# A change to a kernel

A Trainium2 kernel in raw Bass. Each change is traced through the code before it is run; then its result is given, and at the end why.

## The inputs

From the reference program:

~~~python
D_MODEL = 2048
BATCH = 1
SEQ = 256
DEPTH = 1
HEAD_DIM = 128
SB_HEADS = 8
DSA_HEADS = 8
IDX_HEADS = 16
IDX_DIM = 64
TOPK_MAX = 256
D_FF = 5632
CONV_WIDTH = 3
Q_BLOCK = 128
ROPE_THETA = 10000.0
NORM_EPS = 1e-6
N_MOD = 6
SB_WIDTH = SB_HEADS * HEAD_DIM
DSA_WIDTH = DSA_HEADS * HEAD_DIM
IDX_Q_WIDTH = IDX_HEADS * IDX_DIM
IN_SPLIT_SIZES = (SB_WIDTH, SB_WIDTH, SB_WIDTH, DSA_WIDTH, DSA_WIDTH, DSA_WIDTH,
                  IDX_Q_WIDTH, IDX_DIM, IDX_HEADS, D_MODEL, D_MODEL)
IN_WIDTH = 3 * SB_WIDTH + 3 * DSA_WIDTH + IDX_Q_WIDTH + IDX_DIM + IDX_HEADS + 2 * D_MODEL
N_META = 16
CONV_W = D_MODEL // 2
N_CONV_GROUPS = 16
CONV_K = 3
RWKV_W = D_MODEL // 2
HEAD_N = 64
N_RWKV_HEADS = RWKV_W // HEAD_N
DECAY_LORA = 96
AAA_LORA = 96
GATE_LORA = 256
FFN_K = 3
RMS_EPS = 1e-6
GN_EPS = 64e-5
DECAY_SCALE = math.exp(-0.5)
CONV_COLS = 3 * CONV_W
RWKV_COLS = 3 * RWKV_W + DECAY_LORA + AAA_LORA + GATE_LORA
IN_COLS = CONV_COLS + RWKV_COLS
def setup_inputs(seed=0):
    out = dict(first_inputs(seed))
    for name, value in second_inputs(seed + 1).items():
        if name != "x":
            out[name + "_2"] = value
    return out
def setup_inputs(seed=0):
    import zlib
    import numpy as np
    out = dict(_drawn_inputs(seed))
    spreads = {}
    factors = {'conv_b': 4.674,
     'w_decay_up_2': 8.0,
     'a_up_2': 3.4,
     'k_k_2': 8.0,
     'ln_x_w_2': 2.995,
     'ln_x_b_2': 7.735}
    for name, (base, spread) in spreads.items():
        noise = np.random.default_rng([zlib.crc32(name.encode()), seed]).standard_normal(out[name].shape)
        drawn = base * np.exp(spread * noise) if base else spread * noise
        out[name] = jnp.asarray(drawn.astype(out[name].dtype))
    for name, factor in factors.items():
        out[name] = (out[name] * factor).astype(out[name].dtype)
    return out
~~~

## The kernel

This version passes the check below. Parts that the changes do not touch are left out, as marked.

~~~python
import math
from contextlib import ExitStack
import numpy as np
import concourse.bass as bass
from concourse import mybir
F32 = mybir.dt.float32
F32R = mybir.dt.float32r
I32 = mybir.dt.int32
ACT = mybir.ActivationFunctionType
ALU = mybir.AluOpType
AX = mybir.AxisListType.X
P = 128
D = 2048
WORK = 18432
KD = D // P
T = 256
META = 16
# ... lines 18 to 26 left out
SLOT = KH * UNIT
NSLOT = 4
LATE = 512
NLATE = 4 * D // LATE
# ... lines 31 to 46 left out
KW = W // P
# ... lines 48 to 64 left out
CONSTS = [("ident", P), ("tri", P), ("heads", P), ("past", 384), ("seen", 384), ("invf", 2), ("sign", 2),
          ("strict", L), ("incl", L), ("first", L)] + [(f"level{b}", L) for b in LEVELS]
STREAM = [("ada", 1, 32, 4, 1), ("sb", 4, 6, 3, 1), ("ki", 1, 2, 2, 3), ("qi", 1, 8, 4, 1), ("dsa", 4, 6, 3, 1),
          ("merge", 8, 6, 3, 1), ("wo", 4, 4, 4, 1), ("up", 11, 8, 4, 1), ("down", 11, 4, 4, 1),
          ("conv2", 4, 6, 3, 1), ("rkv", 3, 8, 4, 1), ("lora", 1, 4, 4, 2),
          ("mix2", 2, 8, 4, 1), ("up2", 11, 8, 4, 1), ("down2", 11, 4, 4, 1)]
PLAN = {p[0]: p for p in STREAM}
# ... lines 72 to 79 left out
    count, before = [0] * NSLOT, {}
    for name, iters, units, slots, dmas in STREAM:
        before[name] = list(count)
# ... lines 83 to 86 left out
    count, before = 0, {}
# ... lines 88 to 94 left out
def first(i):
    return isinstance(i, int) and i == 0
class Steps:
    def __init__(self, eng, sem):
        self.eng, self.sem, self.base, self.i, self.per, self.n = eng, sem, 0, 0, 0, 0
    def begin(self, i, per=None):
        if first(i) or (per is not None and self.per == 0):
            self.base, self.n = self.base + self.n, 0
        if first(i) and per is None:
            self.i, self.per = 0, 0
        else:
            self.i, self.per = i, self.n if per is None else per
        self.n = 0
    def end(self):
        assert self.per == 0 or self.n == self.per, (self.n, self.per)
    def leave(self, count):
        self.base, self.i, self.per, self.n = self.base + count * self.per, 0, 0, 0
    def mark(self, ins):
        self.n += 1
        ins.then_inc(self.sem, 1)
    def wait(self):
        self.eng.wait_ge(self.sem, self.base + self.i * self.per + self.n)
# ... lines 117 to 131 left out
def build(nc, A, out):
    before, unit0 = landed_before(), units_before()
    with ExitStack() as ctx:
# ... lines 135 to 141 left out
        def sem(name):
            return ctx.enter_context(nc.semaphore(name))
        bank = ctx.enter_context(nc.psum_tensor("bank", [P, 8, 512], F32))
        ring = sb("ring", [P, NSLOT, SLOT])
        whi_at = cursor[0]
        whi = sb("whi", [P, 2, SLOT], F32R)
        wlo = sb("wlo", [P, 2, SLOT], F32R)
# ... lines 149 to 155 left out
        fT = sb("fT", [P, KD, NT], at=hhi_at)
# ... lines 157 to 170 left out
        late_ring = sb("late_ring", [P, NSLOT, LATE], at=xhi_at)
# ... lines 172 to 186 left out
        def const(name):
            lo, hi = cw[name]
            return consts[:, lo:hi]
# ... lines 190 to 201 left out
            return views
        def tile(t, i):
            return t[:, i, :] if isinstance(i, int) else t[:, bass.ds(i, 1), :].rearrange("p a n -> p (a n)")
        def weights(slot, k, n):
            return ring[:, slot, 0:k * n].rearrange("p (k n) -> p k n", k=k)
        def parts(u, k, n):
            return tuple(w[:, u % 2, 0:k * n].rearrange("p (k n) -> p k n", k=k) for w in (whi, wlo))
        params_in, consts_in, pos_in = sem("params_in"), sem("consts_in"), sem("pos_in")
        x_loaded = sem("x_loaded")
        landed = [sem(f"landed{s}") for s in range(NSLOT)]
        hi_done, lo_done, used = sem("hi_done"), sem("lo_done"), sem("used")
        x_hi, x_lo = sem("x_hi"), sem("x_lo")
        tile_done = sem("tile_done")
        h_scaled, h_hi, h_lo = sem("h_scaled"), sem("h_hi"), sem("h_lo")
        y_hi, y_lo = sem("y_hi"), sem("y_lo")
        ada_used, ada_summed = sem("ada_used"), sem("ada_summed")
        late_landed = [sem(f"late_landed{n}") for n in range(NSLOT)]
        late_used, late_summed = sem("late_used"), sem("late_summed")
        lora_landed, gate_landed = sem("lora_landed"), sem("gate_landed")
        phase_done = sem("phase_done")
        act_step, dve_step, pool_step = sem("act_step"), sem("dve_step"), sem("pool_step")
        ones_set = sem("ones_set")
        stored = sem("stored")
        squared, summed, rooted, normed, shifted = (sem(n) for n in ("squared", "summed", "rooted", "normed", "shifted"))
        z_done, s_done, o_done, zm_done, sp_done, l_done, d_done, w_done = (
            sem(n) for n in ("z_done", "s_done", "o_done", "zm_done", "sp_done", "l_done", "d_done", "w_done"))
        q_read, k_read, v_read, q2_read, k2_read, v2_read = (
            sem(n) for n in ("q_read", "k_read", "v_read", "q2_read", "k2_read", "v2_read"))
        angle_done, sines, dots_done, relu_done, relu_used = (
# ... lines 231 to 236 stand in the diff
        meta_loaded = sem("meta_loaded")
        b_copied, x_read = sem("b_copied"), sem("x_read")
        c_copied, own_done, lora_ready, tap2_done, silu2_done = (
            sem(n) for n in ("c_copied", "own_done", "lora_ready", "tap2_done", "silu2_done"))
        kk_squared, kk_summed, kk_floored, kk_rooted = (sem(n) for n in ("kk_squared", "kk_summed", "kk_floored", "kk_rooted"))
        cum_done, exps_done, feat_done, n_raw, g0_done, t0_raw, t0_ready, nm_ready, w1_raw, w1_ready, tg_raw, tg_ready = (
            sem(n) for n in ("cum_done", "exps_done", "feat_done", "n_raw", "g0_done", "t0_raw", "t0_ready", "nm_ready",
                             "w1_raw", "w1_ready", "tg_raw", "tg_ready"))
        task_done, tok_read, mat_read, x_raw, x_ready, u_raw, u_ready, h_raw, h_ready, y_raw, pair_done = (
            sem(n) for n in ("task_done", "tok_read", "mat_read", "x_raw", "x_ready", "u_raw", "u_ready", "h_raw", "h_ready",
                             "y_raw", "pair_done"))
        mean_raw, centred, y_squared, var_raw, var_read, gate_tiles = (
            sem(n) for n in ("mean_raw", "centred", "y_squared", "var_raw", "var_read", "gate_tiles"))
        loraup_tiles, loraup_evac = sem("loraup_tiles"), sem("loraup_evac")
        evac = {n: sem(f"{n}_evac") for n, *_ in STREAM}
        def arrived(eng, phase, u, i):
            _, _, units, slots, dmas = PLAN[phase]
            n = 16 * dmas
            eng.wait_ge(landed[u % slots], before[phase][u % slots] + n * (u // slots + 1) + i * (n * (units // slots)))
        def multiplied(eng, phase, u, i):
            eng.wait_ge(used, twice(phase, u, i) + 2)
        def twice(phase, u, i):
            return i * (2 * PLAN[phase][2]) + 2 * (unit0[phase] + u)
        def half_of(t, u, h, n):
            return t[:, u % 2, h * SLOT // 2:(h * SLOT + n) // 2]
        def round_unit(phase, u, i, n=SLOT):
            arrived(nc.scalar, phase, u, i)
            for h in range(2):
                if unit0[phase] or u >= 2 or not isinstance(i, int) or i:
                    nc.scalar.wait_ge(used, twice(phase, u, i) + (h - 3))
                nc.scalar.activation(half_of(whi, u, h, n), ring[:, u % PLAN[phase][3], h * n // 2:(h + 1) * n // 2], ACT.Copy)\
                    .then_inc(hi_done, 1)
        def rest_unit(phase, u, i, n=SLOT):
            for h in range(2):
                nc.vector.wait_ge(hi_done, twice(phase, u, i) + (h + 1))
                nc.vector.tensor_tensor(half_of(wlo, u, h, n), ring[:, u % PLAN[phase][3], h * n // 2:(h + 1) * n // 2],
                                        half_of(whi, u, h, n).bitcast(F32), ALU.subtract).then_inc(lo_done, 1)
        def is_split(pe, phase, u, h, i):
            pe.wait_ge(lo_done, twice(phase, u, i) + (h + 1))
        KI_N = KH * 144
        def ahead(split, phase, i, last):
            for u in range(2):
                if last:
                    if phase in AFTER:
# ... lines 281 to 286 stand in the diff
            xunit0[name] = n_x
            n_x += PLAN[name][1] * PLAN[name][2]
        def x_number(phase, u, i):
            return i * PLAN[phase][2] + (xunit0[phase] + u)
        def x_buf(t, u, n):
            return t[:, u % 2, 0:n]
        def round_x(phase, u, i, srcs):
            if isinstance(i, int) and i == 0 and u < 2:
                pass
            else:
                nc.scalar.wait_ge(used, twice(phase, u, i) - 2)
            at = 0
            for src in srcs:
                n = src.shape[-1]
                last = nc.scalar.activation(xhi[:, u % 2, at:at + n], src, ACT.Copy)
                at += n
            last.then_inc(x_hi, 1)
        def rest_x(phase, u, i, srcs):
            nc.vector.wait_ge(x_hi, x_number(phase, u, i) + 1)
            at = 0
            for src in srcs:
                n = src.shape[-1]
                last = nc.vector.tensor_tensor(xlo[:, u % 2, at:at + n], src, xhi[:, u % 2, at:at + n].bitcast(F32), ALU.subtract)
                at += n
            last.then_inc(x_lo, 1)
        def threefold(out_ap, a, b, start, stop):
            kw = dict(skip_group_check=True)
            nc.tensor.matmul(out_ap, a[0], b[0], start=start, stop=False, **kw)
            nc.tensor.matmul(out_ap, a[0], b[1], start=False, stop=False, **kw)
            return nc.tensor.matmul(out_ap, a[1], b[0], start=False, stop=stop, **kw)
# ... lines 317 to 335 left out
        late_acc = work[:, WORK - LATE:WORK]
        acc = work[:, 0:2 * D].rearrange("p (b n) -> p b n", b=2)
        past, seen = const("past"), const("seen")
        gates_at = 2 * 8 * T + KD * T + 2 * KD * T
        gates = work[:, gates_at:gates_at + 4 * T].rearrange("p (a t) -> p a t", a=4)
        assert gates_at + 4 * T <= WORK - LATE
# ... lines 342 to 350 left out
        temp8, temp8b = fT[:, 0:KW, :], fT[:, KW:KD, :]
        def pair_tiles(par):
            t = (fT, other)[par]
# ... lines 354 to 357 left out
        hflat = fT[:].rearrange("p k t -> p (k t)")
# ... lines 359 to 364 left out
        TOLD = {name: n * KD for n, name in enumerate(("wo", "down", "g_final", "mixed", "down2", "result"))}
# ... lines 366 to 371 left out
        def _(sp):
# ... lines 373 to 377 left out
            def phase(name, units):
                _, count, per, slots, _ = PLAN[name]
                def read(u, i):
                    return (ada_used, i * per + (u + 1)) if name == "ada" else (lo_done, twice(name, u, i) + 2)
                def body(i):
                    for u in range(per):
                        if first(i) and u < slots:
# ... lines 385 to 391 left out
                for s in range(slots):
                    free[s] = read(per - slots + s, count - 1)
# ... lines 394 to 398 left out
            def halves_of(name, w, col0, step):
                slots = PLAN[name][3]
# ... lines 401 to 427 left out
            phase("wo", row_units(A["w_o"]))
# ... lines 429 to 431 left out
            phase("down", row_units(A["w_down"]))
# ... lines 433 to 452 left out
            phase("down2", row_units(A["w_down_2"]))
            for q in range(4):
                k = slice(q * KD // 4, (q + 1) * KD // 4)
                sp.wait_ge(tile_done, TOLD["result"] + k.stop)
# ... lines 457 to 488 left out
        def scaled(dst, src, g, n):
            def apply(k):
                nc.vector.scalar_tensor_tensor(dst[:, k, :], src[:, k, :], g[:, k:k + 1], rms[:, 0:n], ALU.mult, ALU.mult)\
                    .then_inc(tile_done, 1)
            return apply
        handed = {"act": 0, "dve": 0}
        def hand_act(n, shift=None):
            m = handed["act"]
            handed["act"] += 1
            for k in range(KD):
                nc.scalar.wait_ge(h_scaled, KD * m + k + 1)
                if shift is None:
                    ins = nc.scalar.activation(hhi[:, k, 0:n], hT[:, k, 0:n], ACT.Copy)
# ... lines 502 to 524 left out
        x1 = res[:, :, META:NT]
        h1 = (hhi[:, :, 0:T], hlo[:, :, 0:T])
        @block.tensor
        def _(pe):
# ... lines 529 to 534 left out
            for b in range(2):
                pe.wait_ge(ada_used, (b + 1) * KD)
                for m in range(KD):
                    last = nc.tensor.matmul(bank[:, 1, b * KD + m:b * KD + m + 1], acc[:, b, m * P:(m + 1) * P],
                                            ones[:, 0:1], start=True, stop=True)
                last.then_inc(ada_summed, 1)
            def late_sum(b):
                pe.wait_ge(late_used, b * KD + KD)
                for m in range(LATE // P):
                    col = b * (LATE // P) + (LATE_AT + m)
# ... lines 545 to 552 left out
            def project(phase, n, i, token_major, dst):
                for quarter in range(4):
                    half = quarter // 2
                    if first(i) and n == 0 and phase == "sb":
# ... lines 557 to 559 left out
                    for t in range(2):
                        tt = slice(t * P, (t + 1) * P)
                        for k in halves(quarter):
# ... lines 563 to 567 left out
                            last = threefold(bank[:, dst, t * T:(t + 1) * T], a, b, kk_ == 0 and t == 0,
# ... lines 569 to 574 left out
            def sb(i, head=True, tail=True):
                if head:
                    if not first(i):
# ... lines 578 to 587 left out
                if not first(i):
# ... lines 589 to 591 left out
                if tail:
                    for e in range(2):
                        pe.wait_ge(sp_done, i * 2 + (e - 1))
                        sp_ = s_e[:, e, :]
                        nc.tensor.matmul(bank[:, 6 + e, 0:T], const("tri"), sp_[:, 0:T], start=True, stop=False)
                        nc.tensor.matmul(bank[:, 6 + e, P:T], ones[:], sp_[:, T:384], start=False, stop=True)
                        nc.tensor.matmul(bank[:, 6 + e, T:384], const("tri"), sp_[:, T:384], start=True, stop=True)\
                            .then_inc(s_done, 1)
                if head:
                    if not first(i):
# ... lines 602 to 615 left out
            for quarter in range(4):
                half = quarter // 2
                is_split(pe, "ki", half, quarter % 2, 0)
                w = [half_of(x, half, quarter % 2, KI_N).rearrange("p (k n) -> p k n", k=KH // 2) for x in (whi, wlo)]
                tiles_in = [(k, quarter * (KH // 2) + k) for k in range(KH // 2)]
                for k, kk_ in tiles_in:
                    threefold(bank[:, 6, 0:T], [x[:, k, 0:P] for x in w], [x[:, kk_, :] for x in h1], kk_ == 0, kk_ == KD - 1)
                for t in range(2):
                    for k, kk_ in tiles_in:
                        last = threefold(bank[:, 7, t * IDX_HEADS:(t + 1) * IDX_HEADS],
# ... lines 626 to 628 left out
            def pair_of_tiles(phase, s, i, rhs, width, free):
                for quarter in range(4):
                    half = quarter // 2
                    if first(i) and s == 0 and phase in ("up", "conv2", "up2"):
# ... lines 633 to 635 left out
                    for t in range(2):
# ... lines 637 to 639 left out
                        for k in halves(quarter):
                            last = threefold(bank[:, q, 0:width], [x[:, k, t * P:(t + 1) * P] for x in w],
# ... lines 642 to 658 left out
            def dsa(i, head=True, tail=True):
                if head:
                    if not first(i):
# ... lines 662 to 671 left out
                if not first(i):
# ... lines 673 to 675 left out
                if tail:
                    for e in range(2):
                        pe.wait_ge(probs_done, i * 2 + (e - 1))
                        for n in range(3):
                            last = nc.tensor.transpose(bank[:, 6 + e, n * P:(n + 1) * P], s_c[:, e, n * P:(n + 1) * P],
                                                       const("ident"))
                        last.then_inc(turned, 1)
                if head:
                    if not first(i):
# ... lines 685 to 694 left out
            def merge(i):
                def free(q):
                    if not first(i):
                        pe.wait_ge(merge_read[q // 2], i * 2 + (q % 2 - 1))
                for s in range(2):
                    for h in range(2):
                        is_split(pe, "merge", s, h, i)
                        w = parts(s, KW, UNIT)
                        for t in range(2):
                            if h == 0:
                                free(2 * s + t)
                            for k in halves(h):
                                last = threefold(bank[:, 2 * s + t, 0:T], [x[:, k, t * P:(t + 1) * P] for x in w],
                                                 [x[:, s * KW + k, :] for x in (yhi, ylo)], k == 0, k == KW - 1)
                        last.then_inc(used, 1)
                if not first(i):
                    pe.wait_ge(merge_read[3], i * 2)
                    late_sum(i + 7)
                for s in (2, 3):
                    for quarter in range(4):
# ... lines 715 to 717 left out
                        for t in range(2):
                            if quarter == 0:
                                free(2 * s + t)
                            for k in halves(quarter):
                                last = threefold(bank[:, 2 * s + t, 0:T], [x[:, k, t * P:(t + 1) * P] for x in w],
                                                 [x[:, half * KH + k, :] for x in h1], half == 0 and k == 0,
                                                 half == 1 and k == KH - 1)
                        last.then_inc(used, 1)
            repeat(pe, 8, merge)
            pe.wait_ge(merge_read[3], 16)
            late_sum(NLATE - 1)
            phase_end(pe, 6)
            def linear(phase, src, free=None):
                _, count, per, _, _ = PLAN[phase]
                def body(i):
                    def bank_free(q):
                        if not first(i):
                            if free:
                                free(i, q)
                            else:
                                pe.wait_ge(evac[phase], i * per + (q + 1 - per))
                    for s in range(per // 2):
                        pair_of_tiles(phase, s, i, *src(s), bank_free)
                repeat(pe, count, body)
            def by_rows(phase):
                _, count, per, _, _ = PLAN[phase]
                def body(i):
                    for u in range(per):
                        pe.wait_ge(x_lo, x_number(phase, u, i) + 1)
# ... lines 747 to 758 stand in the diff
            phase_end(pe, 8, meet=False)
            handed_on[0] += 1
            linear("up", lambda s: (h1, T))
            phase_end(pe, 9)
            by_rows("down")
            phase_end(pe, 10, meet=False)
            norm_pe(pe, T, free=(tile_done, TOLD["down"] + 2))
            phase_end(pe, 11, meet=False)
            norm_pe(pe, NT)
            phase_end(pe, 12, meet=False)
            handed_on[0] += 1
            hboth = (hhi, hlo)
            linear("conv2", lambda s: (hboth, NT), free=lambda i, q: pe.wait_ge((b_copied, c_copied, x_read)[q // 2], i * 2 + (q % 2 - 1)))
            phase_end(pe, 13)
            linear("rkv", lambda s: (hboth, NT))
            phase_end(pe, 14)
            linear("lora", lambda s: (hboth, NT))
            pe.wait_ge(lora_landed, 32)
            pe.wait_ge(lora_ready, 2)
            for u in range(2):
                for j in range(KW):
                    if u == 0:
                        if j == 0:
                            pe.wait_ge(evac["lora"], 4)
                    else:
                        pe.wait_ge(loraup_evac, j + 1)
                    nc.tensor.matmul(bank[:, j, 0:NT], ring[0:LORA, 2, u * W + j * P:u * W + (j + 1) * P],
                                     wdad[0:LORA, u, :], start=True, stop=True).then_inc(loraup_tiles, 1)
            for j in range(KW):
                pe.wait_ge(kk_squared, 1)
                pe.wait_ge(loraup_evac, KW + j + 1)
                nc.tensor.matmul(bank[:, j, 0:NT], const("heads"), temp8[:, j, :], start=True, stop=True).then_inc(kk_summed, 1)
# ... lines 791 to 796 left out
            def recur(i, par):
                cum, cumc, cpm, Ep, Em, Epm, k2, bb, kt, bt, rkr, vt, AR, ecm, mids = pair_tiles(par)
                rows = [slice(0, RN), slice(RN, P)]
                def task(n):
# ... lines 801 to 805 left out
                    if n < 3:
                        src = (kt, bt, vt)[n]
                        for c in range(NC):
                            last = nc.tensor.transpose(bank[0:L, b, c * P:(c + 1) * P], chunk(src, c), const("ident"))
# ... lines 810 to 815 left out
                    else:
                        last = nc.tensor.matmul(bank[:, b, 0:NT], const("heads"), rkr, start=True, stop=True)
# ... lines 818 to 825 left out
                for e in range(2):
                    pe.wait_ge(g0_done, i * 2 + (e + 1))
                    for c in range(NC):
                        last = nc.tensor.transpose(bank[0:L, 2 + e, c * L:(c + 1) * L], G[0:L, e, c * L:(c + 1) * L],
                                                   const("ident")[0:L, 0:L])
# ... lines 831 to 896 left out
            for j in range(KW):
                nc.tensor.matmul(bank[:, j, 0:NT], const("heads"), zr[:, j, :], start=True, stop=True).then_inc(mean_raw, 1)
            for j in range(KW):
                pe.wait_ge(y_squared, j + 1)
                nc.tensor.matmul(bank[:, j, 0:NT], const("heads"), kk[:, j, :], start=True, stop=True).then_inc(var_raw, 1)
# ... lines 902 to 907 left out
            def mix(i):
                for u in range(8):
                    pe.wait_ge(x_lo, x_number("mix2", u, i) + 1)
                    w = parts(u, 2, W)
                    for k in range(2):
                        is_split(pe, "mix2", u, k, i)
                        for m in range(KW):
                            if not first(i) and u == 0 and k == 0:
                                pe.wait_ge(evac["mix2"], i * KW + (m + 1 - KW))
                            last = threefold(bank[:, m, 0:NT], [x[:, k, m * P:(m + 1) * P] for x in w],
# ... lines 918 to 930 left out
            by_rows("down2")
            phase_end(pe, 22, meet=False)
            norm_pe(pe, T, free=(tile_done, TOLD["down2"] + 2))
            phase_end(pe, 23)
        @block.scalar
        def _(act):
# ... lines 937 to 941 left out
            norm_act(act, x1, T, step)
# ... lines 943 to 950 left out
            def overlapped(body, count, per):
                body(0, tail=False)
                with act.Fori(1, count - 1) as i:
                    step.begin(i - 1, per)
                    body(i)
                    step.end()
                step.begin(count - 2, per)
# ... lines 958 to 961 left out
            def attended(i, o_sem, yT):
                act.wait_ge(o_sem, i * 2)
                for e in range(2):
                    if e == 0:
                        nc.scalar.activation(tile(yT, i * 2 - 2), bank[:, 3, 0:T], ACT.Copy)
                    else:
                        nc.scalar.activation(tile(yT, i * 2 - 1), bank[:, 3, T:2 * T], ACT.Copy)
# ... lines 969 to 1002 left out
            def dsa(i, head=True, tail=True, last=False):
# ... lines 1004 to 1016 left out
                if tail:
                    for e in range(2):
                        act.wait_ge(turned, i * 2 + (e - 1))
                        nc.scalar.activation(s_f[:, e, :], bank[:, 6 + e, 0:384], ACT.Copy).then_inc(turned_read, 1)
# ... lines 1021 to 1024 left out
            overlapped(dsa, 4, 0)
            phase_end(act, 5)
            nc.scalar.activation(yhi[:], work[:, 0:KD * T].rearrange("p (k t) -> p k t", k=KD), ACT.Copy).then_inc(y_hi, 1)
            def merge(i, last):
                for u in range(2, 6):
                    round_unit("merge", u, i)
                if not first(i):
                    act.wait_ge(merged, i * 2)
                for s in (2, 3):
                    if s == 3:
                        ahead(round_unit, "merge", i, last)
                    multiplied(act, "merge", 2 * s - 1, i)
                    for t in range(2):
                        nc.scalar.activation(gates[:, 2 * s + t - 4, :], bank[:, 2 * s + t, 0:T], ACT.Sigmoid)\
                            .then_inc(merge_read[s], 1)
            rotated(act, 8, merge)
            phase_end(act, 6)
            def by_rows_act(phase, src):
                _, count, per, _, _ = PLAN[phase]
                def body(i, last):
                    if first(i):
                        for u in range(2):
                            round_x(phase, u, i, src(u, i))
                    for u in range(2, per):
                        round_x(phase, u, i, src(u, i))
                        round_unit(phase, u, i)
                    for u in range(2):
                        if not last:
                            round_x(phase, u, i + 1, src(u, i + 1))
                            round_unit(phase, u, i + 1)
# ... lines 1055 to 1060 stand in the diff
            hand_act(T, mod[:, 3, :])
            phase_end(act, 8)
            def linear_act(phase, read):
                _, count, per, _, _ = PLAN[phase]
                def body(i, last):
                    for s in range(per // 2):
                        if s < per // 2 - 1:
                            round_unit(phase, 2 * s + 2, i)
                            round_unit(phase, 2 * s + 3, i)
                        elif phase != "lora":
                            ahead(round_unit, phase, i, last)
                        read(s, i)
                rotated(act, count, body)
            def up(s, i):
                if s == 0 and not first(i):
                    act.wait_ge(acted, i * 4)
                multiplied(act, "up", 2 * s + 1, i)
                for t in range(2):
                    q = 2 * s + t
                    f = 4 * i + (2 * (s // 2) + t + (KF if s % 2 else 0))
                    nc.scalar.activation(cv[:, q, 0:T], bank[:, q, 0:T], ACT.Identity, scale=pcol("conv_w", 4 * KF + f),
                                         bias=pcol("conv_b", f)).then_inc(tap_done, 1)
                if s % 2:
                    for t in range(2):
                        act.wait_ge(evac["up"], i * 8 + (2 * s - 2 + t + 1))
                        nc.scalar.activation(sa[:, s - 1 + t, :], cv[:, 2 * s - 2 + t, 0:T], ACT.Silu).then_inc(silu_done, 1)
            linear_act("up", up)
            phase_end(act, 9)
            by_rows_act("down", lambda u, i: [tile(actT, i * 4 + u)])
            phase_end(act, 10, meet=False)
            norm_act(act, x1, T, step, ready=(tile_done, TOLD["down"]))
# ... lines 1092 to 1094 left out
            norm_act(act, res, NT, step, ready=(tile_done, TOLD["g_final"]))
            hand_act(NT)
            phase_end(act, 12)
            def conv2(s, i):
                if s < 2:
                    if s == 0 and not first(i):
                        act.wait_ge(evac["conv2"], i * 2)
                    multiplied(act, "conv2", 2 * s + 1, i)
                    for t in range(2):
                        nc.scalar.activation((bs, cs)[s][:, t, :], bank[:, 2 * s + t, 0:NT], ACT.Copy)\
# ... lines 1105 to 1107 left out
            def rkv(s, i):
                multiplied(act, "rkv", 2 * s + 1, i)
                for t in range(2):
# ... lines 1111 to 1113 left out
                    nc.scalar.activation(tile(zr, f), bank[:, q, 0:NT], ACT.Copy, scale=m).then_inc(own_done, 1)
# ... lines 1115 to 1119 left out
            def lora(s, i):
                multiplied(act, "lora", 2 * s + 1, i)
                for dst, src, m in lora_parts[2 * s:2 * s + 2]:
                    nc.scalar.activation(dst, src, ACT.Copy, scale=m).then_inc(own_done, 1)
# ... lines 1124 to 1135 left out
            def decays(i, par):
# ... lines 1137 to 1142 left out
                nc.scalar.activation(vt, tile(zr, i + 2 * KW), ACT.Copy).then_inc(exps_done, 1)
            def recur(i, par, last):
                nl = len(LEVELS)
                for e in range(2):
                    act.wait_ge(t0_raw, i * 2 + (e + 1))
                    nc.scalar.activation(TT[0:L, e, :], bank[0:L, 2 + e, 0:NT], ACT.Copy).then_inc(t0_ready, 1)
                for l in range(nl):
                    for e in range(2):
                        n = 2 * l + e
                        act.wait_ge(w1_raw, i * 2 * nl + (n + 1))
                        nc.scalar.activation(W1[0:L, e, :], bank[0:L, e, 0:NT], ACT.Copy).then_inc(w1_ready, 1)
                        if n < 3:
                            act.wait_ge(task_done, i * 10 + (n + 1))
                            dst = (tokK, tokB, tokV)[n]
                            nc.scalar.activation(dst[0:L, :, :].rearrange("p a t -> p (a t)"), bank[0:L, 6 + n % 2, :], ACT.Copy)\
# ... lines 1158 to 1160 left out
                for c in range(NC):
                    act.wait_ge(x_raw, i * NC + (c + 1))
                    nc.scalar.activation(Xs[0:L, :].rearrange("p (a v) -> p a v", a=2), bank[0:L, 0:2, 0:RN], ACT.Copy).then_inc(x_ready, 1)
                act.wait_ge(y_raw, i + 1)
                y = tile(zr, i)
                nc.scalar.activation(y[0:RN, :], bank[0:RN, 4, 0:NT], ACT.Copy)
                nc.scalar.activation(y[RN:P, :], bank[RN:P, 5, 0:NT], ACT.Copy).then_inc(pair_done, 1)
# ... lines 1168 to 1181 left out
            def mix(i, last):
                def src(u):
                    return [yconv[:, k, :] if k < KW else zr[:, k - KW, :] for k in (2 * u, 2 * u + 1)]
                if first(i):
# ... lines 1186 to 1198 left out
            norm_act(act, fT, NT, step, ready=(evac["mix2"], 0))
            phase_end(act, 19, meet=False)
            norm_act(act, res, NT, step, ready=(tile_done, TOLD["mixed"]))
            hand_act(NT)
            phase_end(act, 20)
            def up2(s, i):
                if s == 0 and not first(i):
                    act.wait_ge(evac["up2"], i * 8)
                if s % 2 == 0:
                    multiplied(act, "up2", 2 * s + 1, i)
                    for t in range(2):
                        nc.scalar.activation(cv[:, 2 * s + t, 0:T], bank[:, 2 * s + t, HALO:T + HALO], ACT.Copy,
# ... lines 1211 to 1217 left out
            by_rows_act("down2", lambda u, i: [tile(actT, i * 4 + u)])
            phase_end(act, 22, meet=False)
            norm_act(act, fT[:, :, 0:T], T, step, ready=(tile_done, TOLD["down2"]))
            phase_end(act, 23)
        @block.vector
        def _(dve):
# ... lines 1224 to 1236 left out
            for n in range(4):
# ... lines 1238 to 1241 left out
                step(nc.vector.tensor_scalar(angles[:, 0, :], posf, const("invf")[:, f:f + 1], None, ALU.mult))
# ... lines 1243 to 1251 left out
            for b in range(2):
                for k in range(KD):
                    u = b * KD + k
                    arrived(dve, "ada", u, 0)
                    if k == 0:
                        ins = nc.vector.tensor_scalar(acc[:, b, :], ring[:, u % NSLOT, :], cact[:, k:k + 1], None, ALU.mult)
                    else:
                        dve.wait_ge(ada_used, u)
                        ins = nc.vector.scalar_tensor_tensor(acc[:, b, :], ring[:, u % NSLOT, :], cact[:, k:k + 1],
                                                             acc[:, b, :], ALU.mult, ALU.add)
# ... lines 1262 to 1268 left out
            norm_dve_handing(dve, x1, gain[:, 0, :], T, step, mod[:, 0, :])
            dve.wait_ge(sines, 4)
            step(nc.vector.tensor_scalar(tabs128[:, 0, 0:T], tabs128[:, 0, 0:T], const("sign")[:, 0:1], None, ALU.mult))
            nc.vector.tensor_scalar(tabs64[:, 0, :], tabs64[:, 0, :], const("sign")[:, 1:2], None, ALU.mult)
# ... lines 1273 to 1275 left out
            def late(b, j0, j1):
                for j in range(j0, j1):
# ... lines 1278 to 1280 left out
                    if j == 0:
                        if not first(b):
# ... lines 1283 to 1288 left out
            def overlapped(body, count, per):
                body(0, tail=False)
                with dve.Fori(1, count - 1) as i:
                    step.begin(i - 1, per)
                    body(i)
                    step.end()
                step.begin(count - 2, per)
# ... lines 1296 to 1299 left out
            def sb(i, head=True, tail=True, last=False):
# ... lines 1301 to 1308 left out
                if head:
                    multiplied(dve, "sb", 1, i)
# ... lines 1311 to 1319 left out
                if head:
                    late(i, 3, 6)
                    rest_unit("sb", 5, i)
                    multiplied(dve, "sb", 3, i)
# ... lines 1324 to 1330 left out
                if head:
                    late(i, 6, KD if last else 11)
                    ahead(rest_unit, "sb", i, last)
                    multiplied(dve, "sb", 5, i)
# ... lines 1335 to 1353 left out
            multiplied(dve, "ki", 1, 0)
            rope(kiT, bank[:, 6, 0:T], T, tabs64, 32, evac["ki"], 1)
            nc.vector.tensor_copy(small[:, 0:2 * IDX_HEADS], bank[:, 7, 0:2 * IDX_HEADS]).then_inc(evac["ki"], 1)
            for q in range(8):
# ... lines 1358 to 1362 left out
                multiplied(dve, "qi", q // 2 * 2 + 1, 0)
# ... lines 1364 to 1390 left out
            def dsa(i, head=True, tail=True, last=False):
# ... lines 1392 to 1401 left out
                if head:
                    multiplied(dve, "dsa", 1, i)
# ... lines 1404 to 1412 left out
                if head:
                    late(i + 4, 0, 6)
                    rest_unit("dsa", 5, i)
                    multiplied(dve, "dsa", 3, i)
# ... lines 1417 to 1419 left out
                    multiplied(dve, "dsa", 5, i)
# ... lines 1421 to 1437 left out
                    for t in range(2):
                        dve.wait_ge(merge_read[2 + s], i * 2 + (t + 1))
                        nc.vector.tensor_tensor(gates[:, 2 * s + t, :], gates[:, 2 * s + t, :],
                                                bank[:, 2 * s + t, 0:T], ALU.mult).then_inc(merge_read[s], 1)
                for t in range(2):
                    dve.wait_ge(merge_read[1], i * 2 + (t + 1))
                    nc.vector.tensor_tensor(tile(mergedT, i * 2 + t), gates[:, t, :], gates[:, 2 + t, :],
                                            ALU.add).then_inc(merged, 1)
            rotated(dve, 8, merge)
            dve.wait_ge(late_summed, NLATE)
            step(nc.vector.tensor_tensor(flat[:, 2 * KD:6 * KD], bank[:, 7, LATE_AT:LATE_AT + 4 * KD],
                                         param("b_ada", 2 * KD, 6 * KD), ALU.add))
            nc.vector.scalar_tensor_tensor(gain[:, 1, :], mod[:, 4, :], 1.0, param("g_ffn"), ALU.add, ALU.mult)
            nc.vector.tensor_scalar(mod[:, 2, :], mod[:, 2, :], 1.0, None, ALU.add)
            step(nc.vector.tensor_scalar(mod[:, 5, :], mod[:, 5, :], 1.0, None, ALU.add))
            phase_end(dve, 6)
            def by_rows_dve(phase, src):
                _, count, per, _, _ = PLAN[phase]
                def body(i, last):
                    if first(i):
                        for u in range(2):
                            rest_x(phase, u, i, src(u, i))
                    for u in range(2, per):
                        rest_x(phase, u, i, src(u, i))
                        rest_unit(phase, u, i)
                    for u in range(2):
                        if not last:
                            rest_x(phase, u, i + 1, src(u, i + 1))
                            rest_unit(phase, u, i + 1)
                    if last:
# ... lines 1468 to 1476 stand in the diff
            phase_end(dve, 7)
            norm_dve_handing(dve, x1, gain[:, 1, :], T, step, mod[:, 3, :])
            phase_end(dve, 8)
            def linear_dve(phase, read, per_steps=None):
                _, count, per, _, _ = PLAN[phase]
                def body(i, last):
                    step.begin(i)
                    for s in range(per // 2):
                        if s < per // 2 - 1:
                            rest_unit(phase, 2 * s + 2, i)
                            rest_unit(phase, 2 * s + 3, i)
                        elif phase != "lora":
                            ahead(rest_unit, phase, i, last)
                        read(s, i)
                    step.end()
                rotated(dve, count, body)
                step.leave(count)
            def up(s, i):
                for t in range(2):
                    q = 2 * s + t
                    f = 4 * i + (2 * (s // 2) + t + (KF if s % 2 else 0))
                    dve.wait_ge(tap_done, i * 8 + (q + 1))
                    c, b = cv[:, q, 0:T], bank[:, q, 0:T]
                    step(nc.vector.scalar_tensor_tensor(c[:, 1:T], b[:, 0:T - 1], pcol("conv_w", 2 * KF + f), c[:, 1:T],
                                                        ALU.mult, ALU.add))
                    nc.vector.scalar_tensor_tensor(c[:, 2:T], b[:, 0:T - 2], pcol("conv_w", f), c[:, 2:T],
                                                   ALU.mult, ALU.add).then_inc(evac["up"], 1)
                if s % 2:
                    for t in range(2):
                        dve.wait_ge(silu_done, i * 4 + (s - 1 + t + 1))
# ... lines 1507 to 1511 left out
            by_rows_dve("down", lambda u, i: [tile(actT, i * 4 + u)])
            add_gated("down", mod[:, 5, :])
            phase_end(dve, 10)
            norm_dve(dve, T, step, scaled(x1, x1, param("g_final"), T))
# ... lines 1516 to 1522 left out
            def conv2(s, i):
                if s < 2:
                    return
                multiplied(dve, "conv2", 5, i)
# ... lines 1527 to 1572 left out
            def mask(name):
                return const(name)[0:L, :].unsqueeze(1).to_broadcast([L, NC, L])
# ... lines 1575 to 1600 left out
            def recur(i, par, last_pair):
# ... lines 1602 to 1604 left out
                if not first(i):
                    dve.wait_ge(pair_done, i)
                for e in range(2):
# ... lines 1608 to 1610 left out
                    step(nc.vector.tensor_tensor(by_chunk(G[0:L, e, :]), by_chunk(N[0:L, e, :]), mask("first"), ALU.mult))
                    nc.vector.tensor_tensor(by_chunk(G[0:L, e, :]), by_chunk(G[0:L, e, :]),
                                            const("ident")[0:L, 0:L].unsqueeze(1).to_broadcast([L, NC, L]), ALU.add)\
# ... lines 1614 to 1685 left out
            def mix(i, last):
                def src(u):
                    return [yconv[:, k, :] if k < KW else zr[:, k - KW, :] for k in (2 * u, 2 * u + 1)]
                if first(i):
# ... lines 1690 to 1699 left out
                multiplied(dve, "mix2", 7, i)
                for m in range(KW):
                    nc.vector.tensor_copy(tile(fT, i * KW + m), bank[:, m, 0:NT]).then_inc(evac["mix2"], 1)
                if not last:
                    rest_x("mix2", 1, i + 1, src(1))
                    rest_unit("mix2", 1, i + 1)
            rotated(dve, 2, mix)
            phase_end(dve, 18)
            def add_normed(g, n, dst):
                def apply(k):
                    step(nc.vector.scalar_tensor_tensor(fT[:, k, 0:n], fT[:, k, 0:n], param(g, k), rms[:, 0:n], ALU.mult, ALU.mult))
                    nc.vector.tensor_tensor(dst[:, k, :], dst[:, k, :], fT[:, k, 0:n], ALU.add).then_inc(tile_done, 1)
                return apply
            norm_dve(dve, NT, step, add_normed("g_post_mix", NT, res))
            phase_end(dve, 19)
            norm_dve_handing(dve, res, param("g_pre_ffn"), NT, step)
            phase_end(dve, 20)
            def up2(s, i):
                for t in range(2):
                    if s % 2 == 0:
                        q = 2 * s + t
                        f = 4 * i + (s + t)
                        dve.wait_ge(tap2_done, i * 4 + (s + t + 1))
                        step(nc.vector.scalar_tensor_tensor(cv[:, q, 0:T], bank[:, q, 1:T + 1], pcol("conv_ffn", f + KF),
                                                            cv[:, q, 0:T], ALU.mult, ALU.add))
                        nc.vector.scalar_tensor_tensor(cv[:, q, 0:T], bank[:, q, 0:T], pcol("conv_ffn", f),
                                                       cv[:, q, 0:T], ALU.mult, ALU.add).then_inc(evac["up2"], 1)
                    else:
                        q = 2 * s + t
                        if t == 0:
                            multiplied(dve, "up2", 2 * s + 1, i)
                        dve.wait_ge(silu2_done, i * 4 + (s - 1 + t + 1))
                        nc.vector.tensor_tensor(tile(actT, i * 4 + (s - 1 + t)), sa[:, s - 1 + t, :],
                                                bank[:, q, 0:T], ALU.mult).then_inc(evac["up2"], 1)
# ... lines 1734 to 1742 stand in the diff
        @block.gpsimd
        def _(pool):
            pool.wait_ge(phase_done, 3 * 2)
            def late_loads(b):
                for j in range(KD):
                    if not first(b) or j >= NSLOT:
                        pool.wait_ge(late_used, b * KD + (j + 1 - NSLOT))
                    v = feature_major(A["w_ada"])[:, j:j + 1, :]
                    v = v[:, :, 2 * D:2 * D + LATE] if isinstance(b, int) else v[:, :, bass.ds(b * LATE + 2 * D, LATE)]
                    nc.gpsimd.dma_start(late_ring[:, j % NSLOT:j % NSLOT + 1, :], v).then_inc(late_landed[j % NSLOT], 16)
            repeat(pool, NLATE, late_loads)
            pool.wait_ge(consts_in, 16)
            def recur(i):
                nl = len(LEVELS)
                for l, b in enumerate(LEVELS):
                    for e in range(2):
                        if l == 0:
                            pool.wait_ge(g0_done, i * 2 + (e + 1))
                        if l >= 2:
                            pool.wait_ge(w1_raw, i * 2 * nl + (2 * (l - 2) + e + 1))
                        nc.gpsimd.tensor_tensor(
                            NM[0:L, l % 2, e * NT:(e + 1) * NT].rearrange("p (c t) -> p c t", c=NC),
                            N[0:L, e, :].rearrange("p (c t) -> p c t", c=NC),
                            const(f"level{b}")[0:L, :].unsqueeze(1).to_broadcast([L, NC, L]), ALU.mult).then_inc(nm_ready, 1)
            repeat(pool, KW, recur)
def constant_block():
    where, width = offsets(CONSTS)
    c = np.zeros((P, width), np.float32)
    def put(name, a):
        lo = where[name][0]
# ... lines 1773 to 1775 left out
    put("ident", (p == j).astype(np.float32))
# ... lines 1777 to 1795 left out
    put("first", level(1))
# ... lines 1797 to 1837 left out
~~~

## The check

Each version is built for the chip and then run in the instruction-level simulator with its race detector on. The run must end, and the outputs must be finite and agree with the reference within bounds. A version can fail by a data race, a semaphore race, a deadlock, NaN or inf, wrong values, a read of memory that it has not written, or a refusal by the build. The simulator fills memory that was never written with NaN and refuses most reads of bytes that still belong to an earlier tile.

## Change 1, to the kernel above

~~~diff
--- before.py
+++ after.py
@@ -231,6 +231,7 @@
             sem(n) for n in ("angle_done", "sines", "dots_done", "relu_done", "relu_used"))
         logits_done, max_done, exp_done, probs_done, turned, turned_read, o2_done = (
             sem(n) for n in ("logits_done", "max_done", "exp_done", "probs_done", "turned", "turned_read", "o2_done"))
+        rows_copied, rows_turned = sem("rows_copied"), sem("rows_turned")
         merge_read = [sem(f"merge_read{s}") for s in range(4)]
         merged, tap_done, silu_done, acted = sem("merged"), sem("tap_done"), sem("silu_done"), sem("acted")
         cact_ready = sem("cact_ready")
@@ -281,6 +282,9 @@
                         split(AFTER[phase], u, 0, *((KI_N,) if AFTER[phase] == "ki" else ()))
                 else:
                     split(phase, u, i + 1)
+        ROWS = ("wo", "down", "down2")
+        def turned_tile(f):
+            return bank[:, 4 * (f // 2 % 2) + f // 4, (f % 2) * T:(f % 2 + 1) * T]
         X_PHASES = ("wo", "down", "mix2", "down2")
         xunit0, n_x = {}, 0
         for name in X_PHASES:
@@ -747,12 +751,20 @@
                         b = [x_buf(x, u, T) for x in (xhi, xlo)]
                         for h in range(2):
                             is_split(pe, phase, u, h, i)
-                            for m in range(h * KW, (h + 1) * KW):
-                                last = threefold(bank[:, m // 2, (m % 2) * T:(m % 2 + 1) * T],
-                                                 [x[:, u % 2, m * P:(m + 1) * P] for x in (whi, wlo)], b,
-                                                 first(i) and u == 0 and m % 2 == 0, False)
+                            for t in range(2):
+                                for j in (2 * h, 2 * h + 1):
+                                    last = threefold(bank[:, 4 * t + j, :], [x[:, t * P:(t + 1) * P] for x in b],
+                                                     [x[:, u % 2, j * LATE:(j + 1) * LATE] for x in (whi, wlo)],
+                                                     first(i) and u == 0, False)
                             last.then_inc(used, 1)
                 repeat(pe, count, body)
+                n = ROWS.index(phase)
+                for f in range(KD):
+                    if f % 4 == 0:
+                        pe.wait_ge(rows_copied, n * 8 + 2 * (f // 4 + 1))
+                    for t in range(2):
+                        last = nc.tensor.transpose(turned_tile(f)[:, t * P:(t + 1) * P], acc[:, t, f * P:(f + 1) * P], const("ident"))
+                    last.then_inc(rows_turned, 1)
             by_rows("wo")
             phase_end(pe, 7, meet=False)
             norm_pe(pe, T, free=(tile_done, TOLD["wo"] + 2))
@@ -1055,6 +1067,11 @@
                     if last:
                         ahead(round_unit, phase, i, True)
                 rotated(act, count, body)
+                multiplied(act, phase, per - 1, count - 1)
+                for j in range(4):
+                    for t in range(2):
+                        nc.scalar.activation(acc[:, t, j * LATE:(j + 1) * LATE], bank[:, 4 * t + j, :], ACT.Copy)\
+                            .then_inc(rows_copied, 1)
             by_rows_act("wo", lambda u, i: [tile(mergedT, i * 4 + u)])
             phase_end(act, 7, meet=False)
             norm_act(act, x1, T, step, ready=(tile_done, TOLD["wo"]))
@@ -1468,9 +1485,9 @@
                         ahead(rest_unit, phase, i, True)
                 rotated(dve, count, body)
             def add_gated(phase, gate):
-                multiplied(dve, phase, PLAN[phase][2] - 1, PLAN[phase][1] - 1)
                 for f in range(KD):
-                    nc.vector.scalar_tensor_tensor(x1[:, f, :], bank[:, f // 2, (f % 2) * T:(f % 2 + 1) * T], gate[:, f:f + 1],
+                    dve.wait_ge(rows_turned, ROWS.index(phase) * KD + f // 2 * 2 + 2)
+                    nc.vector.scalar_tensor_tensor(x1[:, f, :], turned_tile(f), gate[:, f:f + 1],
                                                    x1[:, f, :], ALU.mult, ALU.add).then_inc(tile_done, 1)
             by_rows_dve("wo", lambda u, i: [tile(mergedT, i * 4 + u)])
             add_gated("wo", mod[:, 2, :])
@@ -1734,9 +1751,9 @@
             linear_dve("up2", up2)
             phase_end(dve, 21)
             by_rows_dve("down2", lambda u, i: [tile(actT, i * 4 + u)])
-            multiplied(dve, "down2", 3, PLAN["down2"][1] - 1)
             for f in range(KD):
-                nc.vector.tensor_copy(fT[:, f, 0:T], bank[:, f // 2, (f % 2) * T:(f % 2 + 1) * T]).then_inc(tile_done, 1)
+                dve.wait_ge(rows_turned, ROWS.index("down2") * KD + f // 2 * 2 + 2)
+                nc.vector.tensor_copy(fT[:, f, 0:T], turned_tile(f)).then_inc(tile_done, 1)
             phase_end(dve, 22)
             norm_dve(dve, T, step, add_normed("g_post_ffn", T, x1))
             phase_end(dve, 23)
~~~

### Trace

1. The hunks in order.
   - Semaphores `rows_copied` and `rows_turned` are added.
   - `ROWS` lists the three phases, and `turned_tile(f)` maps a feature tile to a bank and a half.
   - `by_rows` on PE swaps operands: x becomes stationary, 512 weight columns move, and the output is `bank[:, 4*t+j, :]`. It then appends 32 transposes from `acc`.
   - `by_rows_act` appends a wait on `used` and eight PSUM copies into `acc`.
   - `add_gated` and the `down2` evacuation swap the `multiplied` wait for `rows_turned` and read `turned_tile(f)`.

2. Operand shapes. `threefold(bank[:, 4 * t + j, :], [x[:, t * P:(t + 1) * P] for x in b], ...)` has a stationary operand of K=128 by 128 tokens and a moving operand `whi[:, u%2, j*512:(j+1)*512]`. The output is 128 tokens by 512 fp32, which is 2 KiB. The Trainium skill's PSUM page limits one matmul output to one bank of 512 fp32, which this fills exactly. The products are a_hi·w_hi, a_hi·w_lo and a_lo·w_hi. The old order had the weights first, and its set was w_hi·x_hi, w_hi·x_lo, w_lo·x_hi, so the same three terms are summed.

3. Split halves. `is_split(pe, phase, u, h, i)` covers ring columns h·1024 to h·1024+1024, since `half_of` uses SLOT/2. SLOT must be 2048, because the old code took m·128 for m to 15. For h=0, j is 0,1 (columns 0–1023); for h=1, j is 2,3 (1024–2047). Every column read has its `lo_done`. `used` still rises twice per unit, on the last matmul of each h.

4. Do the start flags clear another group's partial sum? `first(i) and u == 0` marks one `threefold` call for each (t, j): h=0 starts banks 0,1,4,5 and h=1 starts 2,3,6,7. Each bank holds one group, and only its first product has `start`. Later trips add. The old `m % 2 == 0` condition existed because two tiles shared a bank; that is no longer so. Closed.

5. Evacuation on ACT. `multiplied(act, phase, per - 1, count - 1)` for `wo` (4 trips, 4 units) waits for `used` at the last half of unit 3 of trip 3. At that point all matmuls of the phase are complete, since the tensor-engine page says MATMULs complete in program order. ACT copies j=0: t=0 (bank 0), t=1 (bank 4), then j=1: banks 1, 5, up to banks 3, 7. After j, `rows_copied` is n·8+2(j+1).

6. Do transposes overwrite banks not yet copied? For f=0, PE waits `n*8+2`: banks 0 and 4 are copied. `turned_tile` gives f=0,1 bank 0; f=2,3 bank 4; f=4,5 bank 1; f=6,7 bank 5; f=12,13 bank 3; f=14,15 bank 7. For f in 4j..4j+3 the targets are exactly banks j and 4+j, the ones the wait covers. ACT is meanwhile reading banks of a larger j. Closed, for bank collisions as well.

7. Are the transposes' data right? `acc[:, t, f*P:(f+1)*P]` is tokens by feature tile f, written by the copy of j=f//4, which the wait covers for both t. The result is features by tokens in columns (f%2)·256+t·128. For f=4 that is bank 1, columns 0–255. Four transposes fill a bank; each may clear bits, but the PSUM page says clearing leaves data, so earlier quarters survive. Operands and identity are fp32 and the output is fp32, the same form as the existing `s_c` transposes.

8. DVE reads. The wait is `ROWS.index(phase)*16 + f//2*2 + 2`. `rows_turned` rises once per f, so for f=0 and f=1 it is 2: both tiles of bank 0 are finished. For f=15 it is 16. PE then writes a different bank, so PE never writes the bank DVE reads. `down` runs from 16 to 32 and `down2` from 32 to 48; `rows_copied` runs 8, 16, 24. No early wait can be met by a later phase, because each phase's predecessors have completed.

9. The removed `multiplied(dve, ...)` waits. Do they leave a read unordered? `rows_turned` comes from PE after `rows_copied`, which follows `used`; the chain implies the dropped wait.

10. `norm_pe(pe, T, free=(tile_done, TOLD["wo"] + 2))`. The freed bank used to be tiles 0 and 1, bank 0. `turned_tile(0)` and `turned_tile(1)` are still bank 0, and PE issues the norm after all transposes. Whatever bank-0 dependency that count expressed is kept; the body of `norm_pe` is left out.

11. Who owns `work[:, 0:4096]` when ACT writes `acc`? In `wo`, that range held the attention outputs, copied to `yhi` from `work[:, 0:KD * T]` before merge. `merge` multiplied `ylo`, and barrier 6 has passed. Gates begin at 16384, out of reach. Where `mergedT` and `actT` lie is left out. If either overlaps `acc`, its readers are `round_x` on ACT itself and `rest_x` on DVE, whose `x_lo` PE waits on before the matmuls that raise `used`. All of those reads finish before the first copy, and no later x is taken from them in the phase.

12. Do later writers hit `acc` before the transposes read it? The norm begins on `tile_done` tile by tile, so a squares buffer in `work[:, 0:4096]` would collide. Its place is left out. One indication against it: the first `norm_act(act, x1, T, step)` stands beside `ada`, in which DVE accumulates into the same `acc` and PE reads it. The `up` writes into work wait for matmuls that follow the transposes on PE and need the whole norm.

13. Deadlock. ACT's `ahead(round_unit, ...)` for the next phase stands before the new wait, needing `used` only from units already supplied, as before. PE then waits on ACT, and DVE waits on PE after its own `ahead`. No engine waits for a later item of its own. Banks entering `wo`, `down` and `down2` face the same whole-bank use as before; for `wo`, bank 7's late columns were read by DVE before `phase_end(dve, 6)`.

14. Build. ACT may read PSUM and write SBUF, and no tensor is added, only two semaphores. The groups never set `stop`, yet they use `skip_group_check` and the old evacuation read them the same way.

15. Weighing. The riskiest access is the transpose back into banks the accumulator has just left, closed by `pe.wait_ge(rows_copied, n * 8 + 2 * (f // 4 + 1))` against the bank pairing. Next is reuse of `acc` beside the norm, where part of the evidence is unprinted. No fault was established, so the forecast is that the version passes.

Verdict before the run: it passes the check (chance of passing: 83 in 100).

### Result

The version passed the check. It also gave the right result on a Trainium2 chip.

## Why change 1 passed

A near version failed with a data race:

~~~text
PsumBankConflict: PSUM bank conflict (core 0): DVE READ(bank) and the earlier PE WRITE(bank) both use PSUM bank 0, partitions 0-31, and nothing orders them: the earlier instruction is PE instruction #5780 and engine DVE is only synchronized with PE instructions through #5778.
Prior Instruction I-4024 :  PE Matmult out=[dt.float32@bank_set+384:[[4096, 128], [1, 128]]] in=[dt.float32@consts_59_set:[[1768, 128], [1, 128]], dt.float32@work_72_set+2176:[[18432, 128], [1, 128]]] start_tensor_calc=True stop_tensor_calc=True is_transpose=True tile_size=(128, 128) tile_position=(0, 0)  update:S[rows_turned]++1
[cut]
~~~

From that version to this one:

~~~diff
--- before.py
+++ after.py
@@ -1487,5 +1487,5 @@
             def add_gated(phase, gate):
                 for f in range(KD):
-                    dve.wait_ge(rows_turned, ROWS.index(phase) * KD + f + 1)
+                    dve.wait_ge(rows_turned, ROWS.index(phase) * KD + f // 2 * 2 + 2)
                     nc.vector.scalar_tensor_tensor(x1[:, f, :], turned_tile(f), gate[:, f:f + 1],
                                                    x1[:, f, :], ALU.mult, ALU.add).then_inc(tile_done, 1)
@@ -1753,5 +1753,5 @@
             by_rows_dve("down2", lambda u, i: [tile(actT, i * 4 + u)])
             for f in range(KD):
-                dve.wait_ge(rows_turned, ROWS.index("down2") * KD + f + 1)
+                dve.wait_ge(rows_turned, ROWS.index("down2") * KD + f // 2 * 2 + 2)
                 nc.vector.tensor_copy(fT[:, f, 0:T], turned_tile(f)).then_inc(tile_done, 1)
             phase_end(dve, 22)
~~~

The tightest place is the hand-over of each bank from PE to DVE. `turned_tile(f)` puts tiles f and f+1 (f even) in one bank: f=0 and f=1 are the two halves of bank 0. PE raises `rows_turned` once per tile, after two transposes. `dve.wait_ge(rows_turned, ROWS.index(phase) * KD + f // 2 * 2 + 2)` makes DVE wait for 2 before it reads either half, so PE has left the bank.

The near version waited for `f + 1`. For f=0 that is 1, so DVE could read columns 0–255 of bank 0 while PE still wrote tile 1. The message shows this: the write starts at `bank_set+384`, the second half of tile 1, from `work_72_set+2176`, which is `acc[:, 1, 128:256]`; DVE is synchronized only through #5778, two instructions before #5780. The bytes are disjoint, and the bank is shared.

The deciding rule is in the Trainium skill's PSUM page: two engines must be kept apart by bank × quadrant, not by address. The simulator enforces it, as the message shows. On the other side, `pe.wait_ge(rows_copied, n * 8 + 2 * (f // 4 + 1))` covers banks j and 4+j before PE rewrites them.

The trace in hindsight. The forecast was right. Step 8 decided it: a count of 2 for f=0 and f=1 means both tiles of bank 0 are finished, and PE then moves to another bank. Step 6 closed the ACT-to-PE side. Step 4 is right that `first(i) and u == 0` marks one `threefold` call for each (t, j): the code has no test on k there, and x has a single k per unit. Steps 11 and 12 rested on left-out lines: the places of `mergedT`, `actT` and the norm's buffer. The pass settles those doubts for the simulator, and the chip run gave right values. Step 10 left `norm_pe` unseen; the pass covers it too.

To carry over. When two tiles share a PSUM bank and quadrant and PE fills them one after the other without waiting for the reader in between, check that the reader's semaphore count covers the last PE write to both tiles, not only to the tile it reads.
